# A change to a kernel

A Trainium2 kernel in raw Bass. Each change is traced through the code before it is run; then its result is given, and at the end why.

## The inputs

From the reference program:

~~~python
D_MODEL = 2048
BATCH = 1
SEQ = 512
DEPTH = 2
DEC_BATCH = 8
DEC_SEQ = 16
PAST_LEN = 128
CHUNK = 64
N_A_LAYERS = DEPTH // 2
N_B_LAYERS = DEPTH - N_A_LAYERS
MIX_WIDTH = (3 * D_MODEL) // 4
MEM_WIDTH = D_MODEL // 4
MEM_HEADS = 4
MEM_HEAD_DIM = MEM_WIDTH // MEM_HEADS
N_MEM = 256
SSM_GROUP = 16
SSM_GROUPS = MIX_WIDTH // SSM_GROUP
SSM_STATE = 64
SB_HEAD_DIM = 128
SB_HEADS = MIX_WIDTH // SB_HEAD_DIM
SB_BLOCK = 128
IN_WIDTH = 2 * MIX_WIDTH + 2 * MEM_WIDTH
OUT_WIDTH = MIX_WIDTH + MEM_WIDTH
EPS = 1e-6
DT_MIN = 1e-3
DT_MAX = 1e-1
kernel_name = 'yoco_s5_stickbreaking_stream_step'
~~~

The reference program's inputs, by name, type and shape:

~~~text
x_prompt: float32 [1, 512, 2048]
x_sample: float32 [8, 16, 2048]
cache_k: float32 [8, 128, 12, 128]
cache_v: float32 [8, 128, 12, 128]
cache_mem_k: float32 [2, 8, 256, 4, 128]
cache_mem_v: float32 [2, 8, 256, 4, 128]
state_ssm: float32 [1, 8, 96, 64, 2]
mem_prompt: float32 [1, 256, 2048]
w_in_a: float32 [1, 2048, 4096]
w_out_a: float32 [1, 2048, 2048]
g_pre_a: float32 [1, 2048]
g_post_a: float32 [1, 2048]
ssm_lam_re: float32 [1, 96, 64]
ssm_lam_im: float32 [1, 96, 64]
ssm_log_dt: float32 [1, 96]
ssm_b_re: float32 [1, 96, 64, 16]
ssm_b_im: float32 [1, 96, 64, 16]
ssm_c_re: float32 [1, 96, 16, 64]
ssm_c_im: float32 [1, 96, 16, 64]
ssm_d: float32 [1, 96, 16]
w_glu: float32 [1, 1536, 1536]
b_glu: float32 [1, 1536]
g_kv: float32 [2048]
w_kv: float32 [2048, 3072]
w_in_b: float32 [1, 2048, 4096]
w_out_b: float32 [1, 2048, 2048]
g_pre_b: float32 [1, 2048]
g_post_b: float32 [1, 2048]
w_mem_k: float32 [2, 2048, 512]
w_mem_v: float32 [2, 2048, 512]
~~~

## The kernel

This version passes the check below. Parts that the changes do not touch are left out, as marked.

~~~python
from contextlib import ExitStack
import math
import concourse.bass as bass
from concourse import mybir
F32 = mybir.dt.float32
F32R = mybir.dt.float32r
I32 = mybir.dt.int32
ALU = mybir.AluOpType
ACT = mybir.ActivationFunctionType
AX = mybir.AxisListType
ds = bass.ds
P = 128
D = 2048
KT = D // P
SEQ, NB, DSEQ = 512, 8, 16
NT = SEQ // P + 1
TOK = NT * P
HALF = TOK // 2
MIX, MEMW = 1536, 512
MIXB = MIX // P
NBLK = (2 * MIX + 2 * MEMW) // P
MH, NM = 4, 256
HEADS = MIX // P
EPS = 1e-6
SCALE = 1.0 / math.sqrt(P)
G, ST, GH = 96, 64, 16
PAIRS = G // 2
STEPS = 8
NC = TOK // STEPS
PC = SEQ // STEPS
JB = 8
# ... lines 32 to 40 stand in the diff
    def __call__(self, ins):
        ins.then_inc(self.sem, 1)
        self.n += 1
        return ins
    def count(self):
        return self.n if self.start is None else self.start[1] * self.start[2] + self.n
    def wait(self):
        self.eng.wait_ge(self.sem, self.count())
    def enter(self, i, per):
        self.start = (self.n, i, per)
    def leave(self, times):
        base, i, per = self.start
        assert self.n - base == per, (self.n - base, per)
        self.n = base + per * times
        self.start = None
def build(nc, io, out, scr):
    with ExitStack() as ctx:
        def sb(name, shape, dt=F32):
            return ctx.enter_context(nc.sbuf_tensor(name, shape, dt))
        def sem(name):
# ... lines 61 to 74 stand in the diff
            views = []
            for shape in shapes:
                n = int(math.prod(shape))
                v = FA[:, at:at + n]
                names = "abcde"[:len(shape)]
                if len(shape) > 1:
                    v = v.rearrange("p (" + " ".join(names) + ") -> p " + " ".join(names),
                                    **{names[k]: shape[k] for k in range(len(shape))})
                views.append(v)
                at += n
            assert at <= FN, at
            return views
        class Phase:
            def __init__(self, name, w, units, kts, cw, gcol, first):
                self.name, self.w, self.kts, self.cw, self.gcol, self.first = name, w, kts, cw, gcol, first
                self.upc = units
        phases = {}
        at = 0
        for name, w, kts, cw, gcol, chunks, upc in (
                ("mem", None, 2, RW, None, 4, 8),
                ("in_a", io["w_in_a"][0], 4, CW, 0, 16, 4),
                ("glu", io["w_glu"][0], 3, CW, None, 6, 4),
                ("out_a", io["w_out_a"][0], 2, RW, None, 4, 8),
                ("kv", io["w_kv"], 2, RW, 16, 6, 8),
                ("in_b", io["w_in_b"][0], 4, CW, 32, 16, 4),
                ("out_b", io["w_out_b"][0], 2, RW, None, 4, 8)):
            phases[name] = Phase(name, w, upc, kts, cw, gcol, at)
            phases[name].chunks = chunks
            at += chunks * upc
        UNITS = at
        TABLE = []
        for ph in phases.values():
# ... lines 107 to 146 stand in the diff
        def ahead(split, eng, ph, U, k):
            if isinstance(U, int):
                if U + LEAD < UNITS:
                    nph, nk = TABLE[U + LEAD]
                    split(eng, nph, U + LEAD, nk)
            else:
                split(eng, ph, U + LEAD, (k + LEAD) % ph.upc)
        def three(pe, acc, wh, wl, xh, xl, first, last):
            pe.matmul(acc, wh, xh, start=first, stop=False)
            pe.matmul(acc, wh, xl, start=False, stop=False)
            return pe.matmul(acc, wl, xh, start=False, stop=last)
        s_memset = sem("constants_set")
        s_vecd, s_vect, s_vec = sem("vector_rows_loaded"), sem("vector_rows_turned"), sem("vectors_ready")
        s_act, s_dve, s_pool = sem("scalar_steps"), sem("vector_steps"), sem("gpsimd_steps")
        s_rowd = [sem(f"row_loaded{k}") for k in range(4)]
        s_memd = sem("memory_rows_loaded")
        s_resd = [sem(f"residual_loaded{k}") for k in range(3)]
        s_row = sem("row_normalised")
        s_xt, s_xh, s_xl = sem("rows_turned"), sem("turned_high"), sem("turned_low")
        s_sq, s_rs = sem("squares_summed"), sem("rstd_ready")
        s_bank = {n: sem(f"bank_full_{n}") for n in phases}
        s_ev = {n: sem(f"bank_emptied_{n}") for n in phases}
        s_st = {n: [sem(f"stage_stored_{n}{k}") for k in range(2)] for n in ("mem", "in_a", "in_b")}
        s_par, s_parT, s_parE = sem("params_loaded"), sem("params_turned"), sem("params_copied")
        s_zero = sem("zeros_set")
        s_trig, s_sin, s_pw = sem("angles_ready"), sem("sines_ready"), sem("powers_ready")
        ROW, JUNK, ROW_ = place([(2, D), (D,), (2, D)])
        OUTROW, GB, JUNK2, ss4, RES_ = place([(NT, D), (D,), (RW,), (2, NT, 4), (D,)], at=2 * D)
        ROWS_IN = [ROW[:, 0], ROW[:, 1], ROW_[:, 0], ROW_[:, 1]]
        RES = [ROW[:, 0], ROW[:, 1], RES_]
        (U, CR, SR, CTH, W, FS, FO, KDS, BVT, TZ, HPZ, PW, PB, BR, BV, TMP, CP, BB, DT, KA, DTS) = place(
            [(2 * JB, NC), (2, P), (2 * P,), (384,), (2, JB, NC), (2, NB + 1, JB), (2 * P,), (JB, P), (2 * JB * P,),
             (2 * JB, P), (2, 2, JB, NC), (NPW, 2, PAIRS), (NPW, 2, JB), (2, JB, GH), (2, JB, STEPS, GH),
             (JB * (STEPS + 1) * GH,), (2, JB, STEPS + 1, GH), (2, JB, 2, GH), (G,), (6, 2, JB), (2 * JB,)])
        def x_rows(t):
            if t < NT - 1:
                return io["x_prompt"][0, P * t:P * t + P, :].rearrange("(c s) d -> s c d", s=STEPS)
            return io["x_sample"].rearrange("b (k s) d -> s (b k) d", s=STEPS)
        def x_rows_plain(t):
            if t < NT - 1:
                return io["x_prompt"][0, P * t:P * t + P, :]
            return io["x_sample"].rearrange("b i d -> (b i) d")
        VROW = JUNK[:, 0:P]
        PRM = TMP[:, 0:384].rearrange("p (a m) -> p a m", a=3)
        PRL, DRW, PRD = TMP[:, 384:386], TMP[:, 400:416], TMP[:, 512:640]
        CPF = CP.rearrange("p a b c d -> p (a b c d)")
        WV = BVT
        KST = BVT[:, :].rearrange("p (x j c) -> p x j c", x=4, j=JB)
        YS = W[:, :, :, :].rearrange("p r j c -> p (r j) c")
        def CPT(k, n=1):
            return CPF[:, PAIRS * k:PAIRS * (k + n)]
        s_u, s_crd, s_brd = sem("u_loaded"), sem("c_rows_loaded"), sem("b_loaded")
        s_cT, s_cTe = sem("c_turned"), sem("c_copied")
        s_bv, s_cp, s_bb = sem("bv_ready"), sem("cp_ready"), sem("b_blocks_ready")
        s_wvT, s_wve = sem("wv_turned"), sem("wv_copied")
        s_V, s_Ve = sem("v_products"), sem("v_copied")
        s_kd, s_kde, s_kst, s_tz = sem("lags_product"), sem("lags_copied"), sem("lags_stored"), sem("tz_loaded")
        s_hp, s_fs, s_fT, s_fTe, s_fst = sem("states_ready"), sem("finals_ready"), sem("finals_turned"), sem("finals_copied"), sem("finals_stored")
        s_y, s_ye, s_yst = sem("y_products"), sem("y_ready"), sem("y_stored")
        def prime_ssm(pool):
            for k, (s, n) in enumerate(((s_ye, 3), (s_y, 3), (s_wvT, 1), (s_kd, 1), (s_cp, 1), (s_hp, 1), (s_cT, 1),
                         (s_fT, 1), (s_fTe, 1), (s_yst, 128), (s_fst, 32), (s_kst, 16), (s_kde, 1), (s_bb, 1))):
                pool.memset(marks[0:1, k + 1:k + 2], 0.0).then_inc(s, n)
        def ssm_params(dve, mine):
            dve.wait_ge(s_par, 64)
            mine(dve.tensor_copy(PRM[0:48, 2, :].rearrange("j (q p) -> j q p", q=2),
                                 PRL[0:48, :].unsqueeze(2).broadcast_to([48, 2, ST])))
            dve.tensor_copy(PRD[0:G, :].rearrange("g (t h) -> g t h", h=GH),
                            DRW[0:G, :].unsqueeze(1).broadcast_to([G, STEPS, GH])).then_inc(s_parE, 1)
        def ssm_params2(dve, mine):
            def step(ins):
                mine(ins)
                mine.wait()
            ts, tt, stt = dve.tensor_scalar, dve.tensor_tensor, dve.scalar_tensor_tensor
            def nearest(o, x, factor):
                step(ts(o, x, factor, 12582912.0, ALU.mult, ALU.add))
                step(ts(o, o, -12582912.0, None, ALU.add))
            def exp(o, x, k, r):
                step(ts(x, x, -87.0, 88.0, ALU.max, ALU.min))
                nearest(k, x, 1.4426950408889634)
# ... lines 227 to 273 left out
        def complex_product(eng, mine, dst, a, b, t, ready=None):
            tt = eng.tensor_tensor
# ... lines 276 to 305 left out
        def ssm_pool(pool, mine, i):
            pool.wait_ge(s_cT, i + 1)
            pool.wait_ge(s_memset, 1)
            for q in range(2):
                for j, name in enumerate(("ssm_c_re", "ssm_c_im")):
                    src = io[name][0].rearrange("(x j q) h p -> x q j h p", q=2, j=JB)[ds(i, 1), q].rearrange("o j h p -> (o j) h p")
                    pool.dma_start(CR[:, j, q * ST:q * ST + ST], src).then_inc(s_crd, 16)
            src = io["state_ssm"][0].rearrange("b (x j q) p r -> x b j (q p r)", q=2, j=JB)[ds(i, 1)].rearrange("o b j f -> (o b) j f")
            pool.dma_start(SR[0:64, :], src).then_inc(s_crd, 16)
            for j, name in enumerate(("ssm_b_re", "ssm_b_im")):
                src = io[name][0].rearrange("(x j q) p h -> x (q p) j h", q=2, j=JB)[ds(i, 1)].rearrange("o m j h -> (o m) j h")
                pool.dma_start(BR[:, j, :, :], src).then_inc(s_brd, 16)
# ... lines 318 to 344 left out
        def ssm_pe(pe, ph, i):
# ... lines 346 to 363 left out
            def products_v(part):
# ... lines 365 to 369 left out
                for j in range(4):
                    jj = 4 * part + j
                    for r in range(2):
                        c = r * 2 * NC
                        ins = pe.matmul(PS[:, 4 + j, c:c + 2 * NC], WV[:, (r * JB + jj) * P:(r * JB + jj + 1) * P],
                                        U[:, 2 * jj:2 * jj + 2, :].rearrange("p q c -> p (q c)"), start=(r == 0), stop=True,
# ... lines 376 to 388 left out
            def products_y():
                pe.wait_ge(s_tz, i * 128 + 128)
                pe.wait_ge(s_kde, i + 2)
                for g in range(2 * JB):
                    o = PS[:, 4 + g // 6, (g % 6) * NC:(g % 6 + 1) * NC]
                    pe.matmul(o, TZ[:, g, :], U[:, g, :], start=(g % 6 == 0), stop=False, skip_group_check=True)
# ... lines 395 to 414 left out
        def ssm_act(act, mine, i):
            def early():
# ... lines 417 to 419 left out
                act.activation(CTH[:, 0:P], PS[:, 4, 0:P], ACT.Copy)
                act.activation(CTH[:, P:2 * P], PS[:, 4, P:2 * P], ACT.Copy, scale=-1.0)
                act.activation(CTH[:, 2 * P:384], PS[:, 4, 2 * P:384], ACT.Copy).then_inc(s_cTe, 1)
            def second():
# ... lines 424 to 426 left out
                for q in range(2):
                    r = slice(q * ST, q * ST + ST)
                    ins = act.activation(BB[r, :, :, q, :], BV[r, :, :, STEPS - 1, :], ACT.Copy)
# ... lines 430 to 433 left out
                src = scr["in_a"][ds(i * 2, 2)].rearrange("m (g h) (s c) -> s h (m g) c", h=GH, s=STEPS)
                for s in range(STEPS):
                    act.dma_start(U[s * GH:s * GH + GH, :, :], src[s]).then_inc(s_u, 16)
                act.wait_ge(s_wvT, i + 2)
                for x in range(4):
                    act.activation(WV[:, x * 512:(x + 1) * 512], PS[:, 4 + x, :], ACT.Copy).then_inc(s_wve, 1)
            def copy_v():
                for part in range(2):
# ... lines 442 to 444 left out
                    for j in range(4):
                        for q in range(2):
                            r = slice(q * ST, q * ST + ST)
                            ins = act.activation(W[r, :, 4 * part + j, :],
                                                 PS[r, 4 + j, 0:320].rearrange("p (r q c) -> p r q c", r=2, q=2)[:, :, q, :], ACT.Copy)
                    ins.then_inc(s_Ve, 1)
            def lags():
                act.wait_ge(s_kd, i + 2)
                act.wait_ge(s_kst, i * 16 + 16)
                for x in range(2):
                    ins = act.activation(KDS[0:32, 4 * x:4 * x + 4, :],
                                         PS[0:32, 4 + x, :].rearrange("p (j m) -> p j m", j=4), ACT.Copy)
# ... lines 457 to 460 left out
            def spread_lags():
# ... lines 462 to 464 left out
                src = scr["lags"].rearrange("(x g) h m -> x h g m", g=2 * JB)[ds(i, 1)].rearrange("o h g m -> (o h) g m")
                for s in range(STEPS):
                    act.dma_start(TZ[s * GH:s * GH + GH, :, s * GH:P], src[:, :, 0:P - s * GH]).then_inc(s_tz, 16)
            def late():
                act.wait_ge(s_fT, i + 2)
                act.wait_ge(s_fst, i * 32 + 32)
                act.activation(FO[0:72, :].rearrange("b (m r) -> b r m", r=2),
                               PS[0:72, 7, 0:2 * P].rearrange("b (r m) -> b r m", r=2), ACT.Copy).then_inc(s_fTe, 1)
# ... lines 473 to 482 left out
        def ssm_dve(dve, mine, i):
# ... lines 484 to 516 left out
            def fourth():
# ... lines 518 to 551 left out
                dve.tensor_tensor(YS, U[:], DTS[:].unsqueeze(2).broadcast_to([P, 2 * JB, NC]), ALU.mult).then_inc(s_fs, 1)
# ... lines 553 to 561 left out
        GTMP = [FA[:, FN - KT * TOK - TOK:FN - KT * TOK], MPT[:].rearrange("p t h m -> p (t h m)")[:, 0:TOK]]
        MQ, AM = place([(MH, TOK), (MIXB, TOK)], at=FN - KT * TOK)
# ... lines 564 to 576 left out
        SLOT = {(k, b): sl for k, b, sl in ROWS}
# ... lines 578 to 582 left out
        def layer_wait(eng, l, name, count):
            eng.wait_ge(mm[name], l * PER_LAYER[name] + count)
# ... lines 585 to 592 left out
        def mem_copied(eng, l, x):
            layer_wait(eng, l, "high_copied", TURN[x] + 1)
            layer_wait(eng, l, "low_copied", TURN[x] + 1)
        def mem_pe(pe, l, place_):
            for kind, t in [(k, t) for q, k, t in MEM_STEPS if q == place_]:
                if kind in "KP":
# ... lines 599 to 603 left out
                    if kind == "K":
                        layer_wait(pe, l, f"rows{SLOT['K', t]}", 16 * NTH["K", t])
                        src = MROWS[:, SLOT["K", t]]
                        tiles = [[src[:, mt, h * P:h * P + P] for h in range(MH)] for mt in range(2)]
# ... lines 608 to 677 left out
        def mem_act(act, l, unit):
# ... lines 679 to 688 left out
            for kind, t in [(k, t) for q, k, t in MEM_STEPS if q // 4 == unit]:
                if (kind, t) in TURN:
                    layer_wait(act, l, "turned", TURN[kind, t] + 1)
                if kind == "K":
                    if t == 0:
                        layer_wait(act, 0, "q_ordered", 1)
                    act.activation(KTM(t)[:, :, 0:P], tile_of_banks(6), ACT.Copy).then_inc(mm["high_copied"], 1)
                elif kind == "P":
# ... lines 697 to 700 left out
                    act.activation(MPT[:, 0, :, :], tile_of_banks(6), ACT.Copy).then_inc(mm["high_copied"], 1)
                    if t < NT - 2:
                        exps(t + 1)
                elif kind == "s" and t == NB - 1:
                    layer_wait(act, l, "values", NT - 1)
                    act.activation(MPT[:, 0, :, :], tile_of_banks(4), ACT.Copy).then_inc(mm["high_copied"], 1)
# ... lines 707 to 761 left out
        def mem_pool(pool, l, then):
            for n, (kind, b, slot) in enumerate(ROWS):
# ... lines 764 to 768 left out
                last = [y for y in ROWS[:n] if y[2] == slot][-1:]
                if slot >= 3:
# ... lines 771 to 778 left out
                if kind == "K":
                    src = out["mem_k_prompt"][l, 0] if b == 0 else io["cache_mem_k"][l, b - 1]
                else:
                    src = out["mem_v_prompt"][l, 0] if b < 0 else io["cache_mem_v"][l, b]
                pool.dma_start(MROWS[:, slot], src.rearrange("(t p) h d -> p t (h d)", p=P)).then_inc(mm[f"rows{slot}"], 16)
# ... lines 784 to 788 left out
        GB1, = place([(TOK,)], at=FN - KT * TOK - TOK)
# ... lines 790 to 800 left out
        def fill_high(act, first, k):
            xh, xl, e = fill_views(first, k)
            act.activation(xh, e, ACT.Copy).then_inc(s_fh, 1)
# ... lines 804 to 873 left out
        def sb_pool(pool, mine, i):
            for r in range(2):
# ... lines 876 to 887 left out
                for src, ready, done in ((SP_, s_sp, s_spm), (WT, s_w, s_wm)):
                    loop_wait(pool, ready, h * 3 + 3)
                    for x, c in DIAG + [NEW]:
                        v = src[:, x, c:c + P]
# ... lines 892 to 894 left out
                    v = src[:, NEW[0], NEW[1]:NEW[1] + P].rearrange("p (b i) -> p b i", b=NB)
                    pool.affine_select(out=v, in_=v, compare_op=ALU.is_ge, fill=0.0, base=0,
                                       pattern=[[-DSEQ, NB], [0, DSEQ]], channel_multiplier=1).then_inc(done, 1)
        def sb_act(act, i, r):
            h = i * 2 + r
            def turn():
# ... lines 901 to 905 left out
                for x in range(4):
                    n = min(4, 13 - 4 * x)
                    act.wait_ge(s_kt, h * 4 + 5 + x)
                    act.activation(KTB[:, 4 * x:4 * x + n, :], PS[:, 4 + x, 0:n * P].rearrange("p (j m) -> p j m", m=P), ACT.Copy).then_inc(s_kte, 1)
                act.wait_ge(s_q, h * 16 + 16)
                act.activation(QT[:], QR[:], ACT.Copy, scale=SCALE).then_inc(s_qt, 1)
# ... lines 912 to 923 left out
            def output():
                act.wait_ge(s_ost, h * 16 + 16)
                act.wait_ge(s_o, h * 2 + 3)
                act.activation(OS[:, 0:SEQ], PS[:, 7, :], ACT.Copy).then_inc(s_oe, 1)
                act.wait_ge(s_o, h * 2 + 4)
                act.activation(OS[:, SEQ:TOK], PS[:, 4, 0:P], ACT.Copy).then_inc(s_oe, 1)
# ... lines 930 to 950 left out
        def _(sp):
            def src_wide(w, k, kts, c0, cw):
                return w.rearrange("(k p) n -> p k n", p=P)[:, k * kts:(k + 1) * kts, c0:c0 + cw] if isinstance(c0, int) \
# ... lines 954 to 980 left out
        def unit_stationary(pe, ph, U, k, n, between=None):
            pe.wait_ge(s_wl, U + 1)
            pe.wait_ge(s_wh, U + 1)
            wh, wl = wview(WH, k % RING, ph), wview(WL, k % RING, ph)
            for q in range(4):
# ... lines 986 to 988 left out
                if k == 0 and not (isinstance(n, int) and n == 0):
                    pe.wait_ge(s_ev[ph.name], 4 * n - 3 + q)
                for kt in range(ph.kts):
                    last = k == ph.upc - 1 and kt == ph.kts - 1
                    x = (slice(None), k * ph.kts + kt, slice(h * HALF, h * HALF + HALF))
                    w = (slice(None), kt, slice(m * P, m * P + P))
                    ins = three(pe, PS[:, q, 0:HALF], wh[w], wl[w], XH[x], XL[x], k == 0 and kt == 0, last)
# ... lines 996 to 999 left out
        def unit_moving(pe, ph, U, k, n, tiles, fill=None):
            pe.wait_ge(s_wl, U + 1)
            pe.wait_ge(s_wh, U + 1)
            wh, wl = wview(WH, k % RING, ph), wview(WL, k % RING, ph)
            for t in range(tiles):
                if k == 0 and not (isinstance(n, int) and n == 0):
# ... lines 1006 to 1009 left out
                for kt in range(ph.kts):
                    xh, xl = XH[:, k * ph.kts + kt, P * t:P * t + P], XL[:, k * ph.kts + kt, P * t:P * t + P]
                    first, last = k == 0 and kt == 0, k == ph.upc - 1 and kt == ph.kts - 1
                    pe.matmul(PS[:, t, :], xh, wh[:, kt, :], start=first, stop=False)
                    pe.matmul(PS[:, t, :], xh, wl[:, kt, :], start=False, stop=False)
                    ins = pe.matmul(PS[:, t, :], xl, wh[:, kt, :], start=False, stop=last)
# ... lines 1016 to 1019 left out
        def bank_full(eng, ph, n, q, banks):
            if q == banks - 1:
                eng.wait_ge(s_wu, ph.upc * n + ph.first + ph.upc)
            else:
                eng.wait_ge(s_bank[ph.name], (banks - 1) * n + q + 1)
        def turn_bank(x):
            return 5 + x % 3
        def turn_rows(pe, r, row):
            for kg in range(4):
# ... lines 1029 to 1031 left out
                for j in range(4):
                    kt = 4 * kg + j
                    ins = pe.transpose(PS[:, turn_bank(x), j * P:(j + 1) * P], row[:, kt * P:(kt + 1) * P], ident[:])
# ... lines 1035 to 1045 left out
        def turned_high(act, r):
            for kg in range(4):
                x = 4 * r + kg
                act.wait_ge(s_xt, x + 1)
                act.activation(turned_view(XH, r, kg), bank_view(r, x), ACT.Copy).then_inc(s_xh, 1)
# ... lines 1051 to 1056 left out
        def stage_out(act, ph, n, q, banks, stage, width):
            bank_full(act, ph, n, q, banks)
            act.activation(stage, PS[:, q, 0:width], ACT.Copy).then_inc(s_ev[ph.name], 1)
        def rows_squared(act, src, col, done, junk):
            if done:
                act.wait_ge(s_sq, done)
            act.activation(junk, src, ACT.Square, accum_out=ss[:, col:col + 1]).then_inc(s_sq, 1)
# ... lines 1064 to 1071 left out
        def _(pe):
# ... lines 1073 to 1082 left out
            for j, (src, n) in enumerate(((PRM[0:48, 0, :], 48), (PRM[0:48, 1, :], 48), (PRM[0:48, 2, :], 48), (PRD[0:G, :], G))):
                ins = pe.transpose(PS[:, 7, 64 + 48 * j:64 + 48 * j + n], src, ident[0:n, 0:n])
# ... lines 1085 to 1148 left out
        def _(act):
# ... lines 1150 to 1152 left out
            for U in range(LEAD):
                split_high(act, phases["mem"], U, U)
            act.wait_ge(s_vect, 1)
            act.activation(vec[:, 0:60], PS[:, 7, 0:60], ACT.Copy).then_inc(s_vec, 1)
            act.wait_ge(s_vec, 1)
            ph = phases["mem"]
            for n in range(4):
                for k in range(ph.upc):
                    ahead(split_high, act, ph, ph.first + ph.upc * n + k, k)
# ... lines 1162 to 1182 left out
            def store_blocks(name, n, col, q):
                m, h = q // 2, q % 2
                ph = phases[name]
                if h == 0:
                    if not (isinstance(n, int) and n == 0):
                        act.wait_ge(s_st[name][m], n * 16)
                bank_full(act, ph, n, q, 4)
                act.activation(EST[:, m, h * HALF:h * HALF + HALF], PS[:, q, 0:HALF], ACT.Copy).then_inc(s_ev[name], 1)
                if h == 1:
                    act.wait_ge(s_ev[name], n * 4 + q + 1)
                    dst = scr[name][ds(col * 2 + m, 1)].rearrange("o p n -> (o p) n") if not isinstance(col, int) \
                        else scr[name][col * 2 + m]
                    act.dma_start(dst, EST[:, m, :]).then_inc(s_st[name][m], 16)
            def chunk(name, n, col, aux=()):
                ph = phases[name]
                for k in range(ph.upc):
                    ahead(split_high, act, ph, ph.upc * n + ph.first + k, k)
# ... lines 1200 to 1212 left out
            for n in range(13, 16):
                for k in range(ph.upc):
                    U = ph.upc * n + ph.first + k
                    ahead(split_high, act, ph, U, k)
# ... lines 1217 to 1224 left out
                    if n == 15 and k:
                        act.wait_ge(s_wu, U)
# ... lines 1227 to 1232 left out
            for n in range(ph.chunks):
                for k in range(ph.upc):
                    ahead(split_high, act, ph, ph.upc * n + ph.first + k, k)
# ... lines 1236 to 1261 left out
            def out_rows_squared(l):
                ph = phases[DST[l]]
                for n in range(ph.chunks):
                    for k in range(ph.upc):
                        ahead(split_high, act, ph, ph.upc * n + ph.first + k, k)
# ... lines 1267 to 1282 left out
            def kv_chunk(n, name, col):
                for k in range(ph.upc):
                    ahead(split_high, act, ph, ph.upc * n + ph.first + k, k)
                for t in range(NT):
                    if not (isinstance(n, int) and n == 0):
                        act.wait_ge(s_kvst[t], n * 16)
                    bank_full(act, ph, n, t, NT)
                    act.activation(KV_STAGE[:, t, :], PS[:, t, :], ACT.Copy).then_inc(s_ev["kv"], 1)
# ... lines 1291 to 1315 left out
            for n in range(13, 16):
                for k in range(ph.upc):
                    U = ph.upc * n + ph.first + k
                    ahead(split_high, act, ph, U, k)
# ... lines 1320 to 1332 left out
                    if n == 15 and k:
                        act.wait_ge(s_wu, U)
# ... lines 1335 to 1349 left out
        def _(dve):
# ... lines 1351 to 1353 left out
            for U in range(LEAD):
                split_low(dve, phases["mem"], U, U)
# ... lines 1356 to 1599 left out
def kernel(**inputs):
# ... lines 1601 to 1606 left out
    for name in inputs:
        a = _np.ascontiguousarray(inputs[name])
        arrays[f"in_{name}_dram"] = a
        io[name] = nc.dram_tensor(f"in_{name}_dram", a.shape, _mybir.dt.from_np(a.dtype), kind="ExternalInput").ap()
    out = {name: nc.dram_tensor(f"out_{name}", shape, F32, kind="ExternalOutput").ap() for name, shape in _OUTS}
    scr = {name: nc.dram_tensor(f"scratch_{name}", shape, F32, kind="Internal").ap() for name, shape in _SCRATCH}
# ... lines 1613 to 1615 left out
~~~

## The check

Each version is built for the chip and then run in the instruction-level simulator with its race detector on. The run must end, and the outputs must be finite and agree with the reference within bounds. A version can fail by a data race, a semaphore race, a deadlock, NaN or inf, wrong values, a read of memory that it has not written, or a refusal by the build. The simulator fills memory that was never written with NaN and refuses most reads of bytes that still belong to an earlier tile.

## Change 1, to the kernel above

~~~diff
--- before.py
+++ after.py
@@ -32,9 +32,10 @@
 BATCHES = PAIRS // JB
 CW = 256
 RW = 512
-LEAD = 3
+LEAD = 2
 RING = 4
 NPW = 23
+WL_AT = 192 * 1024
 class Order:
     def __init__(self, eng, sem):
         self.eng, self.sem, self.n, self.start = eng, sem, 0, None
@@ -61,14 +62,15 @@
             return ctx.enter_context(nc.semaphore(name))
         ctx.enter_context(nc.allow_non_contiguous_dma(reason="small tables and states"))
         XH, XL = sb("XH", [P, KT, TOK], F32R), sb("XL", [P, KT, TOK], F32R)
-        RAW = sb("RAW", [P, 2, 1024])
-        WH, WL = sb("WH", [P, RING, 1024], F32R), sb("WL", [P, RING, 1024], F32R)
+        WH = sb("WH", [P, RING, 1024], F32R)
+        WL = nc.alloc_sbuf_tensor_at("WL", [P, RING, 1024], F32R, offset=WL_AT)
+        RAW = nc.alloc_sbuf_tensor_at("RAW", [P, RING, 1024], F32, offset=WL_AT)
         EST = sb("EST", [P, 2, TOK])
         ident, tri, ones = sb("ident", [P, P]), sb("tri", [P, P]), sb("ones", [P, P])
         vec = sb("vec", [P, 64])
         ss, rstd, nhalf = sb("ss", [P, 32]), sb("rstd", [P, 32]), sb("nhalf", [P, NT])
         marks = sb("marks", [1, 40])
-        FN = 20640
+        FN = 22688
         FA = sb("FA", [P, FN])
         PS = ctx.enter_context(nc.psum_tensor("PS", [P, 8, 512], F32))
         def place(shapes, at=0):
@@ -107,40 +109,37 @@
             TABLE += [(ph, k) for c in range(ph.chunks) for k in range(ph.upc)]
         def wview(t, slot, ph):
             return t[:, slot, 0:ph.kts * ph.cw].rearrange("p (k c) -> p k c", k=ph.kts)
-        s_ld = [sem(f"weights_loaded{k}") for k in range(2)]
+        s_ld = [sem(f"weights_loaded{k}") for k in range(RING)]
         s_wh, s_wl, s_wu = sem("weights_high"), sem("weights_low"), sem("weights_used")
         def load_unit(eng, ph, U, k, src):
-            par = k % 2
-            if not (isinstance(U, int) and U < 2):
-                eng.wait_ge(s_wl, U - 1)
-                eng.wait_ge(s_wh, U - 1)
-            eng.dma_start(wview(RAW, par, ph), src).then_inc(s_ld[par], 16)
-        def split_high(eng, ph, U, k):
-            par, slot = k % 2, k % RING
-            eng.wait_ge(s_ld[par], (U - par) * 8 + 16)
+            slot = k % RING
             if not (isinstance(U, int) and U < RING):
                 eng.wait_ge(s_wu, U - RING + 1)
+            eng.dma_start(wview(RAW, slot, ph), src).then_inc(s_ld[slot], 16)
+        def split_high(eng, ph, U, k):
+            slot = k % RING
+            eng.wait_ge(s_ld[slot], (U - slot) * (16 // RING) + 16)
             if ph.gcol is None:
                 n = ph.kts * ph.cw
-                eng.activation(WH[:, slot, 0:n], RAW[:, par, 0:n], ACT.Copy).then_inc(s_wh, 1)
+                eng.activation(WH[:, slot, 0:n], RAW[:, slot, 0:n], ACT.Copy).then_inc(s_wh, 1)
             else:
                 for kt in range(ph.kts):
                     g = ph.gcol + (k % ph.upc) * ph.kts + kt
-                    ins = eng.activation(wview(WH, slot, ph)[:, kt, :], wview(RAW, par, ph)[:, kt, :], ACT.Copy,
+                    ins = eng.activation(wview(WH, slot, ph)[:, kt, :], wview(RAW, slot, ph)[:, kt, :], ACT.Copy,
                                          scale=vec[:, g:g + 1])
                 ins.then_inc(s_wh, 1)
         def split_low(eng, ph, U, k):
-            par, slot = k % 2, k % RING
+            slot = k % RING
             eng.wait_ge(s_wh, U + 1)
             n = ph.kts * ph.cw
             if ph.gcol is None:
-                eng.tensor_tensor(WL[:, slot, 0:n], RAW[:, par, 0:n], WH[:, slot, 0:n].bitcast(F32),
+                eng.tensor_tensor(WL[:, slot, 0:n], RAW[:, slot, 0:n], WH[:, slot, 0:n].bitcast(F32),
                                   ALU.subtract).then_inc(s_wl, 1)
             else:
                 for kt in range(ph.kts):
                     g = ph.gcol + (k % ph.upc) * ph.kts + kt
                     ins = eng.scalar_tensor_tensor(
-                        out=wview(WL, slot, ph)[:, kt, :], in0=wview(RAW, par, ph)[:, kt, :],
+                        out=wview(WL, slot, ph)[:, kt, :], in0=wview(RAW, slot, ph)[:, kt, :],
                         scalar=vec[:, g:g + 1], in1=wview(WH, slot, ph)[:, kt, :].bitcast(F32),
                         op0=ALU.mult, op1=ALU.subtract)
                 ins.then_inc(s_wl, 1)
~~~

### Trace

1. The diff, hunk by hunk.
- Constants: `LEAD` 3 to 2, and a new `WL_AT` = 196608.
- Allocation: `RAW` was `[P, 2, 1024]`. Now `WL` (F32R) and `RAW` (F32), both `[P, RING, 1024]`, sit at the same `offset=WL_AT`. `FN` goes 20640 to 22688.
- Semaphores: `s_ld` goes from 2 to 4.
- `load_unit`: slot `k % RING`; the waits on `s_wl` and `s_wh` are replaced by `s_wu >= U-3`.
- `split_high`: new slot and threshold; its `s_wu` wait is removed.
- `split_low`: reads `RAW[slot]` and writes `WL[slot]` over the same bytes.

2. Space, per partition, in bytes. `XH` and `XL` take 2 x 40960 = 81920, `WH` 16384 (98304), `EST` 5120 (103424), the three 128-column tensors 1536 (104960), `vec` 256 (105216), `ss` and `rstd` 256, `nhalf` 20, `marks` 160 (105652). `FA` is 22688 x 4 = 90752, so the stack ends at 196404, 204 bytes below 196608. `WL` adds 16384 and ends at 212992, about the 208 KiB that the Trainium skill gives as usable on its SBUF page. The earlier sum was 105652 + 82560 + 8192 + 16384 = 212788, also just short of about 208 KiB, so a large unseen tensor is unlikely. Small padding fitted before too. The ordinary tensors do not reach the fixed region.

3. Do the `s_ld` thresholds count correctly? `(U - slot) * (16 // RING) + 16` gives 16 for U = 0, 1, 2, 3; for U = 4, slot 0, 4 x 4 + 16 = 32; for U = 7, slot 3, 32; for U = 100, slot 0, 416, which is 26 loads of 16. This needs U % 4 == k % 4. The `upc` values are 8, 4, 4, 8, 8, 4, 8, and the phase starts are 0, 32, 96, 120, 152, 200, 264, all multiples of 4. The last unit is 295, slot 3: 292 x 4 + 16 = 1184 = 74 x 16. Correct. `ahead` passes `(k + LEAD) % ph.upc`, which keeps the congruence.

4. Can two loads be in flight on one `s_ld[slot]`? Load U+4 waits `s_wu >= U+1`, so unit U was used. The PE used it only after `pe.wait_ge(s_wh, U + 1)`, and that increment follows the split's wait on the full count of load U. Each semaphore therefore has at most one outstanding load, and the skill's DMA warning about partial counts does not bite.

5. Can load U overwrite something live? Take U = 4, slot 0. It waits `s_wu >= 1`. Unit 0's matmuls read `WH` and `WL` slot 0; the increment of `s_wu` is in a left-out line, but the earlier `split_high` relied on the same count for freeing `WH`. Matmuls complete in program order according to the TensorE page. The ACT and DVE reads of `RAW[0]` for unit 0 precede `s_wh` and `s_wl` reaching 1, which the PE waited for. So all three engines are finished with the slot.

6. `split_high` lost its wait on `s_wu`. Is `WH[slot]` free? For U = 4, ACT waits for `s_ld[0] >= 32`; that DMA was issued after `s_wu >= 1`, so its completion carries the PE's completion to ACT. For U = 0 to 3 there is no earlier reader. Ordered transitively.

7. `split_low` waits only `s_wh >= U+1`. Are the loaded bytes present and is ACT finished reading them? `s_wh` is incremented after ACT read `RAW[slot]`, and in the `gcol` branch by the last of the per-`kt` activations on a strict FIFO. That same signal already protected the `WH` reads. The old PE reads of `WL[slot]` end before load U. So DVE's overwrite is ordered after DMA, ACT and PE.

8. Is the in-place write itself legal? `in0` and `out` are the same addresses with the same pattern: 1024 elements, 768 in `glu`, or one `kt` row. The VectorE hazard concerns shifted overlap under 2x_2P. `tensor_tensor` has no 2-port mode, and with exact overlap each element's result lands where its own input was read. All operands start at partition 0, so they share a quadrant. The PE reads `WL` under the F32R name, and the writer of that name is the DVE instruction with an F32R output. The DMA writes only the F32 name `RAW`. Whether some builder check follows aliases by address is not shown by the printed code.

9. `LEAD` = 2. Are all units split once? The startup loop handles units 0 and 1; `ahead` at U = 0 splits 2, at U = 293 splits 295, and stops as `U + LEAD < UNITS`. At the symbolic loops `(k + LEAD) % ph.upc` stays in the phase; the crossings are in static chunks, for example n = 13 to 15, through `TABLE`. At U = 95, unit 97 is glu with k = 1. Complete.

10. Is there a cycle? PE unit U needs split U, which ACT issues at unit U-2, which needs load U, which needs use of unit U-4. First trips: loads 0 to 3 have no wait; splits 0, 1, then 2; PE unit 0 can run, releasing load 4; split 4 is issued at U = 2. The ring itself moves forward. SP's order of loads against its other DMAs is left out. Load U formerly needed split U-2, itself needing `s_wu >= U-5`; now it needs `s_wu >= U-3`. An SP transfer queued behind load U and needed by the PE before unit U-4 ends would close a cycle, but no printed line shows one.

11. Did ACT depend on the removed `s_wu` wait for anything else? Formerly, after `ahead` at U, ACT knew `s_wu >= U`; now it knows only U-1 through the load. The printed places that need the stronger fact state it: `if n == 15 and k: act.wait_ge(s_wu, U)`. The bank copies use `bank_full`, whose last bank waits `ph.upc * n + ph.first + ph.upc`, and earlier banks wait `s_bank`. Left-out fill lines cannot be judged.

12. `FN` moves end-anchored views by 2048 words. `MQ, AM` needs 2560 + 7680 = 10240 and starts at 12448, ending exactly at 22688. `GTMP[0]` and `GB1` start at 11808. The SSM list sums to 20592 words, below both the old and new `FN`. `MQ` formerly began over `HPZ` (8976 to 11536) and now covers `PW`'s tail, `PB`, `BR` and part of `BV`, which feed parameter and block building. `HPZ` holds the states. Against the row views from `2 * D`, `OUTROW` (to 14336), `GB` (to 16384) and `RES_` (16936 to 18984) overlapped the end region before and do now; more of the front is free. The waits of those handovers are left out, and no printed write becomes unordered.

13. Weighing. The riskiest new access is DVE's write of `WL[slot]` over `RAW[slot]`, followed by the next load into those bytes. The first is closed by `eng.wait_ge(s_wh, U + 1)`, the second by `eng.wait_ge(s_wu, U - RING + 1)`. Space, counts and ring progress agree. The remaining risks are hidden SP order (a hang), a hidden overlay in `FA` (a race), and a builder objection to the aliased F32R bytes. The forecast is a pass.

Verdict before the run: it passes the check (chance of passing: 76 in 100).

### Result

The version failed with a data race.

~~~text
RaceCondition: Single-core race (core 0)
WRITE(FA) without proper synchronization with prior op WRITE(RAW_50) that updates weights_loaded1 to 16, but this WRITE only waited on weights_loaded1 >= 0. The prior op is SDMA packets on HWDGE queue of SP (qSPDynamicHW) engines 0,1,2,3,4,5,6,7,8,9,10,11,12,13,14,15 (#3 on engine 0).
Prior Instruction I-57 :  SP DMACopy out=[dt.float32@RAW_50_set+1024:[[4096, 128], [512, 2], [1, 512]]] in=[dt.float32@in_w_mem_k_dram_set+131072:[[512, 128], [65536, 2], [1, 512]]] queue=qSPDynamicHW mode=Copy oob_is_err=True cce_op=AluOpType.bypass single_packet=False ant_dge_precooked=True  update:S[weights_loaded1]+=16
Current Instruction I-10746 :  PL Memset out=[dt.float32@FA_set+19872:[[22688, 128], [1, 512]]] mode=Const constant=0  update:S[zeros_set]++1
~~~

## Trying a fix

The message pairs Pool's `zeros_set` memset of `FA` words 19872 to 20383, which `place` gives to `BB`, with SP's load of unit 1 into `RAW` slot 1. `RAW+1024` at `WL_AT` = 196608 is bytes 200704 to 204800. Step 2's base of 105652 for `FA` puts the memset at 185140 to 187188, so meeting that slot needs a shift of 13517 to 19659 bytes. A 16384-byte reserve below the tensors likely supplies it: `FA` then ends at 212788, inside the fixed block. `WL_AT = 192 * 1024` is the fault. The block must start above `FA`. The old layout ended at 212788 before any shift, so in 229376 bytes the shift is at most 16588, and `FA` now ends by 212992. Moving `WL_AT` there serves `WL` and `RAW` alike; waits would not save weights from the overlap.

~~~diff
--- before.py
+++ after.py
@@ -36,5 +36,5 @@
 RING = 4
 NPW = 23
-WL_AT = 192 * 1024
+WL_AT = 208 * 1024
 class Order:
     def __init__(self, eng, sem):
~~~

With the likely 16384-byte reserve, `FA` ends at 212788 and `WL` and `RAW` fill 212992 to 229376, the end of the 224 KiB partition, so `BB` and slot 1 no longer meet. If the shift came instead from the fixed allocation itself, the block could be refused. The early race may also have hidden one in the moved end views of `FA`, or in left-out lines that relied on the removed `s_wu` wait. The exact space sums favour a pass. Chance of passing: 77 in 100.

The patched version was refused by the build.

~~~text
AssertionError: SBUF tensor WL_49 [212992, 229376) overlaps the runtime-reserved last 8 bytes [229368, 229376) of each SBUF partition; it must end at or below offset 229368
  line 1612, in kernel: build(nc, io, out, scr)
  line 66, in build: WL = nc.alloc_sbuf_tensor_at("WL", [P, RING, 1024], F32R, offset=WL_AT)
~~~

### A second try, on top of the first

The first patch fell short: it was refused at allocation, before the race could be tested, so that cause is neither confirmed nor refuted. `WL` at 212992 with 4 x 1024 words of 4 bytes ends at 229376, while the message reserves 229368 to 229376. The start may therefore be at most 212984. The lower bound is the end of `FA`: 196404 from the printed sizes plus the likely 16384 below them, 212788, or 212800 if the 20 bytes of `nhalf` are padded to 32. `WL_AT = 208 * 1024` is 8 bytes too high. A repair by `WL_AT` alone has to put the block between those bounds. `208 * 1024 - 64` gives 212928 to 229312, clear of both, and serves `RAW` as well, since both allocations use `offset=WL_AT`. No tensor need shrink.

~~~diff
--- before.py
+++ after.py
@@ -36,5 +36,5 @@
 RING = 4
 NPW = 23
-WL_AT = 208 * 1024
+WL_AT = 208 * 1024 - 64
 class Order:
     def __init__(self, eng, sem):
~~~

The block ends 56 bytes below the reserved bytes and, with the likely base, starts at least 128 bytes above `FA`, so both the refusal and the meeting of `BB` with `RAW` slot 1 should go. The 16384 stays an inference, bounded by the race to 13517 to 19659; up to 16512 would fit. Neither run reached the later handovers in `FA`, the aliased `WL` writes or SP's changed order, so a hidden race or hang remains possible. Chance of passing: 80 in 100.

The patched version passed the check.

The passing run confirms that a ring at 212928 is clear of `FA` and of the reserved last bytes. The 16384 below the tensors stays a guess about an allocator that is not printed, and the patched version was not run on a chip. The patch cures the fault: it separates the addresses, adds no wait and gives up no part of the change. `RAW` moves with `WL`, so no other place needs mending.

## Why change 1 failed

Two live tensors must not share bytes unless something orders their accesses and neither overwrites data of the other that is still needed. The rule comes from the memory itself: an access acts on an address, whichever name it goes by. Before the change every one of these tensors came from `sb`, so the allocator kept them apart. `alloc_sbuf_tensor_at` gave that up for `WL` and `RAW`.

With the failing addresses a chip would be harmed too: weight traffic lands in `FA` data, and `BB` needs its zeros because only its diagonal parts are written later. The second run adds an upper bound: a fixed tensor must end at or below the runtime's reserved bytes.

The trace in hindsight. Step 2 went wrong: "The ordinary tensors do not reach the fixed region." It took byte 0 as the start of the ordinary tensors and read the Trainium skill's 208 KiB as a top address. The SBUF page gives 208 KiB as a usable amount, 224 KiB minus scratch, and that amount does not place the scratch. The sum of 105652 is right. The old total of 212788 fits equally well from byte 0 or, ending at 229172, from byte 16384, so it could not confirm the base. Trying both bases against `WL_AT` would have exposed a possible overlap of 16180 bytes before the run.

Step 12 moved views only within `FA` and never set `FA` against `RAW`, so its closing "no printed write becomes unordered" does not follow: the printed `act.activation(BB[r, :, :, q, :], ...)` writes the same `BB` words that the message sets against `RAW`. Step 13's "Space, counts and ring progress agree" inherits the error. Its hidden overlay in `FA` is not this fault, which lies between `FA` and a separate tensor.

To carry over. When a change puts a tensor at a fixed SBUF offset beside allocator-placed ones, establish where the allocator starts and where any scratch or runtime reservation lies. A total that fits the usable size does not prove that the address ranges are disjoint.
